# A change to a kernel

A Trainium2 kernel in Tile. Each change is traced through the code before it is run; then its result is given, and at the end why.

## The inputs

From the reference program:

~~~python
D_MODEL = 1024
BATCH = 1
SEQ = 256
DEPTH = 1
CHUNK = 64
Q_BLOCK = 128
POOL_WINDOWS = (2, 4, 8, 16)
N_POOL_GROUPS = len(POOL_WINDOWS)
POOL_GROUP_DIM = D_MODEL // 8
POOL_DIM = N_POOL_GROUPS * POOL_GROUP_DIM
N_HEADS = 8
HEAD_DIM = D_MODEL // 16
V_HEAD_DIM = 2 * HEAD_DIM
QK_DIM = N_HEADS * 2 * HEAD_DIM
V_DIM = N_HEADS * V_HEAD_DIM
IN_DIM = POOL_DIM + 2 * QK_DIM + V_DIM
D_FF = 4 * D_MODEL
N_BRANCHES = 2
EPS = 1e-6
GRID_W = 64
CTX_LEN = 256
MLA_HEADS = 8
MLA_NOPE = 64
MLA_ROPE = 32
MLA_QK = MLA_NOPE + MLA_ROPE
MLA_V = 64
Q_LORA = 384
KV_LORA = 256
NA_HEADS = 8
NA_DIM = 64
NA_WIN_H = 8
NA_WIN_W = 16
MIX_WIDTH = MLA_HEADS * MLA_V + NA_HEADS * NA_DIM
Q_COLS = Q_LORA + NA_HEADS * NA_DIM
KV_COLS = KV_LORA + MLA_ROPE + 2 * NA_HEADS * NA_DIM
N_GROUPS = 4
EXPERTS_PER_GROUP = 4
N_EXPERTS = N_GROUPS * EXPERTS_PER_GROUP
TOP_K_IN_GROUP = 2
D_EXPERT = 512
ROPE_THETA = 10000.0
NORM_EPS = 1e-6
MASK_VALUE = -1e30
_drawn_inputs = setup_inputs
def setup_inputs(seed=0):
    out = dict(first_inputs(seed))
    for name, value in second_inputs(seed + 1).items():
        if name != "x":
            out[name + "_2"] = value
    return out
def setup_inputs(seed=0):
    import zlib
    import numpy as np
    out = dict(_drawn_inputs(seed))
    spreads = {}
    factors = {'b_gate': 8.0,
     'ctx_2': 3.628,
     'b_mod_2': 5.407,
     'norm_attn_g_2': 8.0,
     'norm_ffn_g_2': 8.0,
     'q_a_norm_g_2': 8.0,
     'kv_a_norm_g_2': 8.0,
     'w_uq_2': 4.327,
     'na_rel_bias_2': 8.0,
     'b_router_group_2': 8.0,
     'b_router_expert_2': 31.8,
     'final_norm_g_2': 9.056}
    for name, (base, spread) in spreads.items():
        noise = np.random.default_rng([zlib.crc32(name.encode()), seed]).standard_normal(out[name].shape)
        drawn = base * np.exp(spread * noise) if base else spread * noise
        out[name] = __import__('jax').numpy.asarray(drawn.astype(out[name].dtype))
    for name, factor in factors.items():
        out[name] = (out[name] * factor).astype(out[name].dtype)
    return out
~~~

## The kernel

This version passes the check below. Parts that the changes do not touch are left out, as marked.

~~~python
import numpy as np
from contextlib import ExitStack, contextmanager
import concourse.bass as bass
import concourse.tile as tile
from concourse import bacc, mybir
from concourse._compat import with_exitstack
from concourse.bass_utils import run_bass_kernel_spmd
from concourse.masks import make_identity
F32 = mybir.dt.float32
F32R = mybir.dt.float32r
I32 = mybir.dt.int32
AF = mybir.ActivationFunctionType
OP = mybir.AluOpType
AX = mybir.AxisListType
PSUM = bass.MemoryType.PSUM
D = 1024
T = 256
H = 8
EPS = 1e-6
NEG = -1e30
LAMBDA_INIT = 0.2
SLOPES = [2.0 ** (-8.0 * (i + 1) / 8) for i in range(8)]
C_GMIX, C_BGATE, C_PSCALE, C_GFFN, C_GQ, C_GK, C_GSUB = 0, 8, 24, 28, 36, 37, 38
C_GATT, C_QA, C_KVA, C_C, C_CC = 39, 47, 50, 52, 60
C_BSH, C_BSC = 68, 76
NCOL = 84
FAR = 4096.0
CAP = 128.0
AHEAD_LOAD = 0
LAT_SFREE = 4.0
LAT_SQ = 2.2
LAT_RSTD = 4.5
LAT_K = 4.5
LAT_POOL = 4.5
LAT_NORM = 6.0
LAT_SM = 9.0
LAT_SPLIT = 3.0
# ... lines 38 to 43 left out
AHEAD_SPLIT = 300
CHAIN = 300
MM = 0.328
MODP = 0
MIXP = 1000
HEADP = 300
PREK = 1
PREO = 1
ACC2 = (0, 1, 5, 7)
TPB = ((4, 5), (4, 5), (4, 4), (4, 3))
MODW = 512
NAVB = 0
ROUTE = 3000
ROT = (None, 7, 12, 9, None, None, None, 0, 6, 3)
FFN_MOD = dict(enumerate(((0,), (1,), (16,), (2,), (3,), (17,), (4,), (5,), (18,), (6,), (7,), (19,), (20,), (21,), (22,), (23,))))
class Jobs:
    def __init__(self):
        self.clock = 0.0
        self.jobs = []
    def add(self, rank, gen):
        self.jobs.append([rank, self.clock, None, gen])
    def run(self):
        while self.jobs:
            ready = [j for j in self.jobs if j[1] <= self.clock and (j[2] is None or j[2]())]
            if not ready:
                self.clock = min(j[1] for j in self.jobs if j[1] > self.clock)
                continue
            job = min(ready, key=lambda j: j[0])
            try:
                step = next(job[3])
            except StopIteration:
                self.jobs.remove(job)
                continue
            cost, wait, cond = (step + (None,))[:3] if isinstance(step, tuple) else (step, 0.0, None)
            self.clock += cost
            job[1], job[2] = self.clock + wait, cond
@with_exitstack
def tile_two_blocks(ctx, tc, a, dbg=None, upto=99):
    nc = tc.nc
    consts = ctx.enter_context(tc.tile_pool(name="consts", bufs=1))
    act = ctx.enter_context(tc.tile_pool(name="act", bufs=1))
    wraw = ctx.enter_context(tc.tile_pool(name="wraw", bufs=4))
    whl = ctx.enter_context(tc.tile_pool(name="whl", bufs=4))
    wk = ctx.enter_context(tc.tile_pool(name="wk", bufs=2))
    dram = ctx.enter_context(tc.tile_pool(name="dram", bufs=1, space=bass.MemoryType.DRAM))
    pp = ctx.enter_context(tc.tile_pool(name="pp", bufs=1, space=PSUM))
    def big(slot, shape, dt, name):
        return act.tile(shape, dt, name=name, tag=f"B{slot}")
    def bank(i, name, dt=F32):
        return pp.tile([128, 512], dt, name=name, tag=f"P{i}")
    mm_i = [0]
    mm_banks = [(0, 1, 2)]
    def mmbank(name):
        b = mm_banks[0]
        mm_i[0] += 1
        return bank(b[mm_i[0] % len(b)], name)
    def dump(name, ap):
        if dbg is not None and name in dbg:
            nc.sync.dma_start(dbg[name], ap.bitcast(F32) if ap.dtype == F32R else ap)
    table = {"load": None, "uses": []}
    def order(later, earlier):
        tc.add_manual_dep(later, earlier.name, mybir.DependencyInfo(mybir.DependencyClass.NoSync,
                                                                    mybir.DependencyReason.DATA), reason="table order")
    def lut(*args, **kw):
        i = nc.scalar.activation(*args, **kw).ins
        if table["load"] is not None:
            order(i, table["load"])
        table["uses"].append(i)
        return i
    def use_table(name):
        i = nc.scalar.preload_act_table_set(name).ins
        for u in table["uses"]:
            order(i, u)
        table["load"] = i
        table["uses"] = []
    matmul, transpose = nc.tensor.matmul, nc.tensor.transpose
    def load(ap, shape=(128, 2048), slot=None):
        if slot is None:
            w = wraw.tile(list(shape), F32, name="w", tag="w")
        else:
            w = big(slot, list(shape), F32, "w")
        with tc.high_priority(offset=AHEAD_LOAD):
            nc.sync.dma_start(w, ap)
        return w
    early = []
    def split(src, n, after=None):
        hi = whl.tile([128, 1024], F32R, name="whi", tag="whi")[:, :n]
        lo = whl.tile([128, 1024], F32R, name="wlo", tag="wlo")[:, :n]
        with tc.high_priority(offset=AHEAD_SPLIT):
            i = nc.scalar.copy(hi, src).ins, nc.vector.tensor_sub(lo, src, hi).ins
            early[:] = [*early, *i][-4:]
        if after is not None:
            for n in range(2):
                order(i[n], after[n])
        return hi, lo
    def split_block(w, after=None):
        parts = [split(w[:, i * 1024:(i + 1) * 1024], 1024, after) for i in range(2)]
        def at(idx, width):
            o = idx * width
            g, r = divmod(o, 1024)
            return parts[g][0][:, r:r + width], parts[g][1][:, r:r + width]
        return at
    def mm3(out, w, x, start, stop):
        i = matmul(out, w[0], x[0], start=start, stop=False).ins
        matmul(out, w[0], x[1], start=False, stop=False)
        matmul(out, w[1], x[0], start=False, stop=stop)
        return i
    def dense_pair(wsrc, xs, name, kt=8, pb=None, raw=None):
        w = split_block(load(wsrc) if raw is None else raw)
        ps = (pb or mmbank(name))
        for m in range(2):
            for k in range(kt):
                hi, lo = w(k, 256)
                mm3(ps[:, m * 256:(m + 1) * 256], (hi[:, m * 128:(m + 1) * 128], lo[:, m * 128:(m + 1) * 128]),
                    (xs[0][:, k, :], xs[1][:, k, :]), k == 0, k == kt - 1)
        return ps
    def dense_steps(ps, w, xs, groups=(range(8),), width=256):
        n = 0
        for g in groups:
            for m in range(2):
                for k in g:
                    hi, lo = w(k, width)
                    o = ps[:, m * 256:(m + 1) * 256]
                    x = xs[0][:, k, :], xs[1][:, k, :]
                    c = slice(m * 128, (m + 1) * 128)
                    last = g is groups[-1] and k == g[-1]
                    matmul(o, hi[:, c], x[0], start=n == 0, stop=False, skip_group_check=True)
                    matmul(o, hi[:, c], x[1], start=False, stop=False, skip_group_check=True)
                    matmul(o, lo[:, c], x[0], start=False, stop=last, skip_group_check=True)
                    n += 1
                    yield MM
    use_table("silu_and_others")
    cols = consts.tile([128, NCOL], F32, name="cols")
    nc.sync.dma_start(cols, a["cols"])
    cs = consts.tile([128, 16], F32, name="cs")
    lut(cs, cols[:, C_C:C_C + 16], AF.Silu)
    use_table("natural_log_exp_and_others")
    xT = big(0, [128, 8, T], F32, "xT")
    first = wraw.tile([128, 2048], F32, name="w", tag="w")
    nc.sync.dma_start(xT[:, 0:2, :], a["xT"][:, 0:2, :])
    nc.sync.dma_start(first[:, 0:1024], a["w_in"][0][:, 0:1024])
    nc.sync.dma_start(xT[:, 2:4, :], a["xT"][:, 2:4, :])
    nc.sync.dma_start(xT[:, 4:6, :], a["xT"][:, 4:6, :])
    nc.sync.dma_start(first[:, 1024:2048], a["w_in"][0][:, 1024:2048])
    nc.sync.dma_start(xT[:, 6:8, :], a["xT"][:, 6:8, :])
    meanD = consts.tile([128, 1], F32, name="meanD")
    nc.gpsimd.memset(meanD, 1.0 / 1024)
    mean256 = consts.tile([128, 1], F32, name="mean256")
    nc.gpsimd.memset(mean256, 1.0 / 256)
    mean384 = consts.tile([128, 1], F32, name="mean384")
    nc.gpsimd.memset(mean384, 1.0 / 384)
    onesf = wk.tile([128, 128], F32, name="onesf", tag="nt", bufs=1)
    nc.gpsimd.memset(onesf, 1.0)
    ones_r = consts.tile([128, 128], F32R, name="ones_r")
    nc.vector.tensor_copy(ones_r, onesf)
    ones = ones_r.bitcast(F32)
    mean64 = consts.tile([128, 2], F32, name="mean64")
    nc.gpsimd.memset(mean64, 0.0)
    nc.gpsimd.memset(mean64[0:64, 0:1], 1.0 / 64)
    nc.gpsimd.memset(mean64[64:128, 1:2], 1.0 / 64)
    ident = consts.tile([128, 128], F32, name="ident")
    make_identity(nc, ident)
    dist = consts.tile([128, 384], F32, name="dist", tag="cA")
    pfix = consts.tile([128, 4, 16], F32, name="pfix", tag="cC")
    lam4 = consts.tile([128, 4], F32, name="lam4")
    neglam = lam4[:, 3:4]
    gq8 = consts.tile([128, 2], F32, name="gq8")
    def col(i, n=1):
        return cols[:, i:i + n]
    def small_inputs():
        nc.sync.dma_start(pfix, a["pfix"])
        nc.sync.dma_start(dist, a["dist"])
        lq = wk.tile([128, 256], F32, name="lq", tag="nt", bufs=1)
        nc.sync.dma_start(lq, a["lambda_qk"].to_broadcast([128, 256]))
        lscr = wk.tile([128, 64], F32, name="lscr", tag="am")
        nc.vector.tensor_tensor_reduce(out=lscr, in0=lq[:, 0:64], in1=lq[:, 64:128], scale=1.0, scalar=0.0,
# ... lines 220 to 222 left out
        lame = consts.tile([128, 2], F32, name="lame")
        lut(lame, lam4[:, 0:2], AF.Exp)
        nc.vector.tensor_sub(lam4[:, 2:3], lame[:, 1:2], lame[:, 0:1])
        nc.vector.tensor_scalar(lam4[:, 3:4], lam4[:, 2:3], -LAMBDA_INIT, None, op0=OP.add)
        nc.vector.tensor_scalar(gq8[:, 0:1], col(C_GQ), 0.125, None, op0=OP.mult)
        nc.vector.tensor_scalar(gq8[:, 1:2], col(C_GSUB), 1.0 - LAMBDA_INIT, None, op0=OP.mult)
    def scaled_split(hi, lo, src, gain):
        nc.scalar.activation(hi, src, AF.Copy, scale=gain)
        nc.vector.scalar_tensor_tensor(lo, src, gain, hi, op0=OP.mult, op1=OP.subtract)
    def copy_split(hi, lo, src):
        nc.scalar.copy(hi, src)
        nc.vector.tensor_sub(lo, src, hi)
    def small(n, name, bufs=2):
        return wk.tile([128, n], F32, name=name, tag=name, bufs=bufs)
    def rstd(out, v, n):
        y = small(16, "ry")[:, :n]
        t = small(16, "rt")[:, :n]
        lut(y, v, AF.Ln)
        e = lut(y, y, AF.Exp, scale=-0.5)
        nc.vector.tensor_mul(t, y, y)
        nc.vector.scalar_tensor_tensor(t, v, -0.5, t, op0=OP.mult, op1=OP.mult)
        nc.vector.scalar_tensor_tensor(out, t, 1.5, y, op0=OP.add, op1=OP.mult)
        return e
    def rstd_dve(out, v, n):
        y = small(4, "dy")[:, :n]
        t = small(4, "dt")[:, :n]
        nc.vector.tensor_scalar(y.bitcast(I32), v.bitcast(I32), 1, None, op0=OP.logical_shift_right)
        nc.vector.tensor_scalar(y.bitcast(I32), y.bitcast(I32), -1, 0x5f3759df, op0=OP.mult, op1=OP.add)
        for i in range(3):
            nc.vector.tensor_mul(t, y, y)
            nc.vector.scalar_tensor_tensor(t, v, -0.5, t, op0=OP.mult, op1=OP.mult)
            nc.vector.scalar_tensor_tensor(out if i == 2 else y, t, 1.5, y, op0=OP.add, op1=OP.mult)
    def squares(src):
        acc = None
        for p in range(4):
            sq = wk.tile([128, 2, T], F32, name="sq", tag="sq")
            nc.scalar.activation(sq, src[:, 2 * p:2 * p + 2, :], AF.Square)
            if acc is None:
                acc = wk.tile([128, T], F32, name="sqa", tag="ny")
                nc.vector.tensor_add(acc, sq[:, 0, :], sq[:, 1, :])
            else:
                nc.vector.tensor_add(sq[:, 0, :], sq[:, 0, :], sq[:, 1, :])
                nc.vector.tensor_add(acc, acc, sq[:, 0, :])
        return acc
    def mean_mm(ps, acc):
        for tb in range(2):
            matmul(ps[:, tb:tb + 1], acc[:, tb * 128:(tb + 1) * 128], meanD, start=True, stop=True)
    def rows_of_cols(ps, c):
        for tb in range(2):
            matmul(ps[:, tb * 128:(tb + 1) * 128], c[:, tb:tb + 1].to_broadcast([128, 128]), ident,
                             start=True, stop=True)
    macc = {}
    MOD_SLOT = {0: 5, 1: 6, 4: 7, 5: 8}
    @contextmanager
    def low_priority(n):
        p = tc.cur_priority
        tc.cur_priority = p + n
        yield
        tc.cur_priority = p + (tc.cur_priority - p - n)
# ... lines 282 to 302 left out
    def mod_sums(j):
# ... lines 304 to 320 left out
        parts = []
        for hf in range(2):
            f = slice(hf * 512, hf * 512 + 512)
            hi = wk.tile([128, 512], F32R, name="mhi", tag="ah")
            lo = wk.tile([128, 512], F32R, name="mlo", tag="al")
            copy_split(hi, lo, macc[j][:, f])
            parts.append((hi, lo))
        yield
        for hf in range(2):
            f = slice(hf * 512, hf * 512 + 512)
            ps = bank(7, "mod")
            matmul(ps, ones_r, parts[hf][0], start=True, stop=False)
            matmul(ps, ones_r, parts[hf][1], start=False, stop=True)
            if j == 4:
                nc.vector.scalar_tensor_tensor(a2row[:, f], ps, 1.0, a2row[:, f], op0=OP.add, op1=OP.mult)
            else:
                nc.scalar.copy(g2row[:, f], ps)
        yield
        if j == 4:
# ... lines 340 to 342 left out
            nc.vector.tensor_copy(a2col, ps[:, 0:8])
    xh = big(1, [128, 8, T], F32R, "xh")
    xl = big(2, [128, 8, T], F32R, "xl")
    for k in range(8):
        scaled_split(xh[:, k, :], xl[:, k, :], xT[:, k, :], col(C_GMIX + k))
    xs = (xh, xl)
    slot12 = big(12, [128, 2560], F32, "macc")
    kxb = slot12[:, 1024:1536]
    mse = consts.tile([128, 2], F32, name="mse")
    epsq = consts.tile([128, 2], F32, name="epsq")
    rcol = consts.tile([128, 2], F32, name="rcol")
    rb = consts.tile([128, T], F32, name="rb", tag="cB")
# ... lines 355 to 364 left out
    J = Jobs()
    done = set()
    ups = []
    def when(*names):
        return lambda: all(n in done for n in names)
    def stats():
        acc = squares(xT)
        yield 0, 9.0
        ms = bank(7, "ms")
        mean_mm(ms, acc)
        nc.vector.tensor_scalar(mse, ms[:, :2], EPS, None, op0=OP.add)
        nc.vector.tensor_scalar(epsq, mse, EPS, None, op0=OP.mult)
        rstd(rcol, mse, 2)
        yield 0.43, 2.0
        rb_ps = bank(7, "rb_ps")
        rows_of_cols(rb_ps, rcol)
        nc.vector.tensor_copy(rb, rb_ps[:, :T])
        small_inputs()
        yield 0.86, 0.5, when("u")
        for b in range(2):
            nc.vector.tensor_mul(upad[:, 2 * b:2 * b + 2, 16:], ups[b].rearrange("p (m t) -> p m t", m=2),
                                 rb.unsqueeze(1).to_broadcast([128, 2, T]))
        wg = big(11, [128, 2, 512], F32R, "wg")
        wgh, wgl = wg[:, 0], wg[:, 1]
        copy_split(wgh, wgl, load(a["w_grp"], (128, 512)))
        for g in range(4):
            yield 0, LAT_POOL
            pool_group(g, wgh, wgl)
            yield 0.35
    def pool_group(g, wgh, wgl):
# ... lines 395 to 397 left out
        while sh < w:
            nxt = wk.tile([128, 16 + T], F32, name="win", tag="sb0")
# ... lines 400 to 404 left out
        mixed = wk.tile([128, T], F32, name="pmix", tag="am")
        nc.vector.scalar_tensor_tensor(mixed, cur[:, 16:], 1.0 / w, upad[:, g, 16:], op0=OP.mult,
                                       op1=OP.subtract)
        mh = wk.tile([128, T], F32R, name="pmh", tag="ah")
        ml = wk.tile([128, T], F32R, name="pml", tag="al")
# ... lines 410 to 415 left out
        ps = mmbank("v")
# ... lines 417 to 427 left out
    def gate_block(g):
        half, j = divmod(g, 4)
        if gates[half] is None:
            gates[half] = big(10 + half, [128, 8, T], F32, "gate")
        ps = mmbank("gate")
        yield from dense_steps(ps, split_block(load(a["w_gate"][g])), xs)
        nc.vector.tensor_mul(gates[half][:, 2 * j:2 * j + 2, :], ps.rearrange("p (m t) -> p m t", m=2),
                             rb.unsqueeze(1).to_broadcast([128, 2, T]))
    pair = {}
    def qk_block(p, n):
        if n == 0:
            pair[p] = {"qk": big(5 + p % 2, [128, 4, 512], F32R, "qk"), "st": bank(7, "st"), "heads": 0}
        s = pair[p]
        w = split_block(load(a["w_in"][(2, 6)[n] + p]))
        ps = mmbank("q") if n == 0 else bank(2, "k")
        yield from dense_steps(ps, w, xs)
        sq = wk.tile([128, 512], F32, name="sq", tag="sq")
        nc.scalar.activation(sq, ps, AF.Square)
        if n == 0:
            scaled_split(s["qk"][:, 0, :], s["qk"][:, 1, :], ps, gq8[:, 0:1])
        J.add(1, qk_stats(p, n, sq, ps))
    def qk_stats(p, n, sq, ps):
# ... lines 450 to 470 left out
        kn = wk.tile([128, 512], F32, name="kn", tag="ny")
        nc.vector.scalar_tensor_tensor(kn, ps, col(C_GK), kxb, op0=OP.mult, op1=OP.mult)
# ... lines 473 to 476 left out
    PARTS = ((0, 128), (128, 256))
    s_free = [0.0]
    def head_lane(j):
        for p in range(4):
            yield 0, 0, when(("qk", p))
            yield 0, max(0.0, s_free[0] - J.clock)
            yield from head(p, j)
    def head(p, j):
# ... lines 485 to 496 left out
        for i in range(2):
# ... lines 498 to 500 left out
            bias = wk.tile([128, 384], F32, name="bias", tag="nt", bufs=1)
            st = wk.tile([128, 384], F32, name="sbias", tag=f"sb{i}")
# ... lines 503 to 527 left out
        am = wk.tile([128, 384], F32, name="am", tag="am")
# ... lines 529 to 536 left out
        ah = wk.tile([128, 384], F32R, name="ah", tag="ah")
        al = wk.tile([128, 384], F32R, name="al", tag="al")
# ... lines 539 to 552 left out
    def heads_norm(p):
# ... lines 554 to 558 left out
        on = wk.tile([128, 512], F32, name="on", tag="ny")
# ... lines 560 to 602 left out
    ml = big(4, [128, 8, T], F32R, "mergel")
    def run(gen):
        for _ in gen:
            pass
    wbp = None
    for p in range(4):
# ... lines 609 to 619 left out
        t1 = wk.tile([128, 512], F32, name="nt", tag="nt", bufs=1)
        t2 = wk.tile([128, 512], F32, name="sq", tag="sq")
        y = wk.tile([128, 512], F32, name="ny", tag="ny")
# ... lines 623 to 630 left out
    LATE = (range(6), range(6, 8))
    x1 = big(9, [128, 8, T], F32, "x1")
# ... lines 633 to 635 left out
        ps = mmbank("wo")
        run(dense_steps(ps, split_block(load(a["w_out"][p])), (mh, ml), LATE))
        x1p = x1[:, 2 * p:2 * p + 2, :].rearrange("p m t -> p (m t)")
# ... lines 639 to 641 left out
    r2 = consts.tile([128, T], F32, name="r2", tag="cB")
    def ffn_stats():
        acc = squares(x1)
        yield
        ms2 = bank(7, "ms2")
        mean_mm(ms2, acc)
        r2c = small(2, "mr")
        nc.vector.tensor_scalar(r2c, ms2[:, :2], EPS, None, op0=OP.add)
        nc.vector.reciprocal(r2c, r2c)
        yield
        r2_ps = bank(7, "r2_ps")
        rows_of_cols(r2_ps, r2c)
        nc.vector.tensor_copy(r2, r2_ps[:, :T])
    mcols = consts.tile([128, 64], F32, name="mcols", tag="cC")
# ... lines 656 to 660 left out
    def take(*shape):
        n = int(np.prod(shape))
        r = route[:, route_at[0]:route_at[0] + n]
        route_at[0] += n
        if len(shape) == 2:
            r = r.rearrange("p (a b) -> p a b", a=shape[0])
        elif len(shape) == 3:
            r = r.rearrange("p (a b c) -> p a b c", a=shape[0], b=shape[1])
        return r
# ... lines 670 to 673 left out
    def modulated(src, n, his, los, banks):
        acc = squares(src)
        yield
        ps = bank(banks[0], "ms")
        mean_mm(ps, acc)
        v = small(2, "mv")
        nc.vector.tensor_scalar(v, ps[:, :2], EPS, None, op0=OP.add)
        r = small(2, "mr")
        rstd(r, v, 2)
        yield
        ps = bank(banks[1], "mrow")
        rows_of_cols(ps, r)
        rrow = wk.tile([128, T], F32, name="rrow", tag="nt", bufs=1)
        nc.scalar.copy(rrow, ps[:, :T])
        for p in range(4):
            t = wk.tile([128, 2, T], F32, name="modt", tag="ny")
            f = wk.tile([128, 2, T], F32, name="modf", tag="am")
            nc.vector.tensor_mul(t, src[:, 2 * p:2 * p + 2, :], rrow.unsqueeze(1).to_broadcast([128, 2, T]))
            for m in range(2):
                k = 2 * p + m
                nc.scalar.activation(f[:, m, :], t[:, m, :], AF.Identity, bias=mcol[:, 2 * n, k:k + 1],
                                     scale=mcol[:, 2 * n + 1, k:k + 1])
            copy_split(his[:, 2 * p:2 * p + 2, :], los[:, 2 * p:2 * p + 2, :], f)
    ctx_state = {}
    def context():
        ctxT = big(3, [128, 8, T], F32, "ctxT")
        nc.sync.dma_start(ctxT, a["ctxT"])
        yield
        ch = big(4, [128, 8, T], F32R, "ch")
        cl = big(5, [128, 8, T], F32R, "cl")
        ctx_state["hc"] = (ch, cl)
        yield from modulated(ctxT, 1, ch, cl, (7, 7))
    plan = {0: [ffn_stats()], 1: [mod_sums(2)], 3: [mod_sums(3)], 6: [mod_sums(0)], 12: [mod_sums(1)], 11: [context()],
            13: [mod_sums(4)], 16: [mod_sums(5)]}
    live = []
    dn = [bank(3 + i, "dn") for i in range(4)]
    for s in range(17):
        if s < 16:
            ps = mmbank("up")
            run(dense_steps(ps, split_block(load(a["w_up"][s])), (fh, fl), LATE if s == 0 else (range(8),)))
            hr = wk.tile([128, 512], F32, name="ny", tag="ny")
            nc.scalar.activation(hr, ps, AF.Relu)
            hs = wk.tile([128, 512], F32, name="hs", tag="nt", bufs=1)
            nc.scalar.activation(hs, hr, AF.Square)
            hh = wk.tile([128, 512], F32R, name="hh", tag="sb0")
            hl = wk.tile([128, 512], F32R, name="hl", tag="sb1")
            copy_split(hh, hl, hs)
            nxt = (hh, hl)
        if s > 0:
            w = split_block(load(a["w_down"][s - 1]))
            for kk in range(2):
                hi, lo = w(kk, 1024)
                for m in range(8):
                    o = dn[m // 2][:, (m % 2) * 256:(m % 2 + 1) * 256]
                    start = s == 1 and kk == 0 and m % 2 == 0
                    stop = s == 16 and kk == 1
                    wh_, wl_ = hi[:, m * 128:(m + 1) * 128], lo[:, m * 128:(m + 1) * 128]
                    ah_, al_ = cur[0][:, kk * 256:(kk + 1) * 256], cur[1][:, kk * 256:(kk + 1) * 256]
                    for n, (u, v) in enumerate(((wh_, ah_), (wh_, al_), (wl_, ah_))):
                        matmul(o, u, v, start=start and n == 0, stop=stop and n == 2, skip_group_check=True)
        cur = nxt
        for i in FFN_MOD.get(s, ()):
            mod_block(i)
        live += plan.get(s, [])
        for g in list(live):
            if next(g, "end") == "end":
                live.remove(g)
    x1b = big(0, [128, 8, T], F32, "x1b")
    for p in range(4):
        t1 = wk.tile([128, 512], F32, name="nt", tag="nt", bufs=1)
        nc.vector.tensor_mul(t1.rearrange("p (m t) -> p m t", m=2), dn[p].rearrange("p (m t) -> p m t", m=2),
                             r2.unsqueeze(1).to_broadcast([128, 2, T]))
        nc.vector.tensor_add(x1b[:, 2 * p:2 * p + 2, :].rearrange("p m t -> p (m t)"), t1,
                             x1[:, 2 * p:2 * p + 2, :].rearrange("p m t -> p (m t)"))
    dump("x1b", x1b)
    mm_banks[0] = (0, 1)
    hxh = big(1, [128, 8, T], F32R, "hxh")
# ... lines 751 to 753 left out
    x1d = dram.tile([128, 8, T], F32, name="x1d")
    nc.scalar.dma_start(x1d, x1b)
    rope = consts.tile([128, 3, T], F32, name="rope", tag="cA")
    nc.scalar.dma_start(rope, a["rope"])
    foldf = wk.tile([128, 2, 128], F32, name="foldf", tag="sq")
    nc.scalar.dma_start(foldf, a["fold"])
    fold = consts.tile([128, 2, 128], F32R, name="fold", tag="cB")
    nc.vector.tensor_copy(fold, foldf)
    J = Jobs()
    done.clear()
    def tokens():
        g = modulated(x1b, 0, hxh, hxl, (7, 2))
        next(g)
        yield 0, 8.5
        next(g)
        yield 0.43, 1.8
        run(g)
        done.add("hx")
        yield 0.86
    nav = [big(7, [128, 4, 512], F32R, "navh"), big(8, [128, 4, 512], F32R, "navl")]
    def na_values():
        wv = [split_block(load(a["w_in2"][4 + b])) for b in range(2)]
        for n in range(2):
            if n == 1:
                yield 0, 3.0, when("hx")
            for b in range(2):
                ps = mmbank("nav")
                for tb in range(2):
                    for k in range(8):
                        mm3(ps[:, tb * 256:(tb + 1) * 256],
                            (srcs[n][0][:, k, tb * 128:(tb + 1) * 128], srcs[n][1][:, k, tb * 128:(tb + 1) * 128]),
                            wv[b](k, 256), k == 0, k == 7)
                        yield MM
                d = [v[:, 2 * n:2 * n + 2, b * 256:(b + 1) * 256] for v in nav]
                copy_split(d[0], d[1], ps.rearrange("p (t c) -> p t c", t=2))
    def proj(ps, w, c0, n, kt=8, width=256, x=None, koff=0):
        x = srcs[n] if x is None else x
        for k in range(kt):
            hi, lo = w(koff + k, width)
            mm3(ps, (hi[:, c0:c0 + 128], lo[:, c0:c0 + 128]), (x[0][:, k, :], x[1][:, k, :]), k == 0, k == kt - 1)
            yield MM
    def na_pair(p):
        w = split_block(load(a["w_in2"][p]))
        nb = load(a["na_bias"][p])
        t = big((3, 6)[p % 2], [128, 3, 512], F32R, "napair")
        psk = mmbank("nak")
        for n in range(2):
            yield from proj(psk[:, n * 256:(n + 1) * 256], w, 0, n)
        copy_split(t[:, 0, :], t[:, 1, :], psk)
        psq = mmbank("naq")[:, :T]
        yield from proj(psq, w, 128, 1)
        qh, ql = t[:, 2, 0:256], t[:, 2, 256:512]
        nc.scalar.activation(qh, psq, AF.Copy, scale=0.125)
        nc.vector.scalar_tensor_tensor(ql, psq, 0.125, qh, op0=OP.mult, op1=OP.subtract)
        J.add(0, ready(("na", p), 1.2))
        pair["na", p] = (qh, ql), (t[:, 0, :], t[:, 1, :]), nb
    def ready(name, wait):
        yield 0, wait
        done.add(name)
    def softmax_pv(name, qs, k, v, e, o, bias=None, scales=None, tb2=(4, 5)):
        ps = []
        for qb in range(2):
# ... lines 816 to 819 left out
            p = wk.tile([128, 512], F32, name="p", tag=("sb0", "sq")[qb])
# ... lines 821 to 837 left out
        for kp2 in range(2):
# ... lines 839 to 843 left out
            ph = wk.tile([128, 512], F32R, name="ph", tag=("ah", "sb1")[kp2])
            pl = wk.tile([128, 512], F32R, name="pl", tag=("al", "am")[kp2])
# ... lines 846 to 854 left out
    def pair_out(kind, p, j):
        def o():
            if (kind, p) not in late:
                late[kind, p] = bank(6, "o2")[0:64, :]
            return late[kind, p][:, j * 256:(j + 1) * 256]
        return o
    def head_end(kind, p, j):
        if kind not in late:
            late[kind] = big(0 if kind == "na" else 6, [128, 2, 4, T], F32R, "oT")
        r = slice(64 * j, 64 * j + 64)
        with tc.high_priority(offset=HEADP):
            copy_split(late[kind][r, 0, p, :], late[kind][r, 1, p, :], late[kind, p][:, j * 256:(j + 1) * 256])
        done.add((kind, "out", p, j))
    def lane(j):
# ... lines 869 to 886 left out
                                  scales=[rq[:, qb:qb + 1] for qb in range(2)], tb2=TPB[p])
            head_end("ml", p, j)
    kvn = big(9, [128, 2, 2, 512], F32R, "kvn")
    qkr = big(12, [128, 2560], F32R, "qkr")
    qlat = qkr[:, 0:1536].rearrange("p (n m t) -> p n m t", n=2, m=3)
    kr = qkr[:, 1536:2560].rearrange("p (n t) -> p n t", n=2)
    rq = consts.tile([128, 2], F32, name="rq")
    q2ms = consts.tile([128, 2], F32, name="q2ms")
    vm = []
    kp = []
    whead = {}
    def kv_lat(n, w):
        ps = mmbank("kvl")
        for m in range(2):
            yield from proj(ps[:, m * 256:(m + 1) * 256], w, m * 128, n)
        J.add(1, kv_norm(n, ps))
    def kv_norm(n, ps):
        sq = wk.tile([128, 512], F32, name="sqk", tag="nt", bufs=1)
        nc.scalar.activation(sq, ps, AF.Square)
        yield 0, 1.2
        st = bank(7, "kvst")
        for m in range(2):
            for tb in range(2):
                c = m * 256 + tb * 128
                matmul(st[:, tb:tb + 1], sq[:, c:c + 128], mean256, start=(m == 0 and tb == 0), stop=(m == 1),
                       skip_group_check=True)
        v = small(2, "mv")
        nc.vector.tensor_scalar(v, st[:, :2], EPS, None, op0=OP.add)
        r = small(2, "mr")
        rstd(r, v, 2)
        yield 0.86, 2.0
        rows_of_cols(st[:, 256:512], r)
        rrow = wk.tile([128, T], F32, name="rrow", tag="nt", bufs=1)
        nc.scalar.copy(rrow, st[:, 256:512])
        y = wk.tile([128, 2, T], F32, name="kvy", tag="ny")
        for m in range(2):
            nc.vector.scalar_tensor_tensor(y[:, m, :], ps[:, m * 256:(m + 1) * 256], col(C_KVA + m), rrow,
                                           op0=OP.mult, op1=OP.mult)
        t = slice(n * 256, (n + 1) * 256)
        copy_split(kvn[:, 0, :, t], kvn[:, 1, :, t], y)
        yield 0.86, 2.5
        done.add(("kv", n))
    def rope_q2():
        w = split_block(load(a["w_in2"][7]))
        ps = mmbank("kr")
        for n in range(2):
            yield from proj(ps[:, n * 256:(n + 1) * 256], w, 0, n)
        t = wk.tile([128, 512], F32, name="krt", tag="nt", bufs=1)
        nc.scalar.copy(t[:, 0:256], ps[:, 0:256])
        nc.vector.tensor_mul(t[:, 256:512], ps[:, 256:512], rope[:, 2, :])
        th = wk.tile([128, 512], F32R, name="krh", tag="ny")
        tl = wk.tile([128, 512], F32R, name="krl", tag="ny")
        copy_split(th, tl, t)
        q2 = mmbank("q2")[:, :T]
        yield from proj(q2, w, 128, 1)
        ps = mmbank("kr2")
        for n, f in ((0, 1), (1, 0)):
            c = slice(n * 256, (n + 1) * 256)
            matmul(ps[:, c], fold[:, f, :], th[:, c], start=True, stop=False)
            matmul(ps[:, c], fold[:, f, :], tl[:, c], start=False, stop=True)
        q_part(2, q2)
        copy_split(kr[:, 0, :], kr[:, 1, :], ps)
        yield 0.43
        yield from q_stats((2,))
    qsq = {}
    def q_part(m, ps):
        qsq[m] = wk.tile([128, T], F32, name="qsq", tag=("nt", "ny", "ny")[m], bufs=(1, None, None)[m])
        nc.scalar.activation(qsq[m], ps, AF.Square)
        scaled_split(qlat[:, 0, m, :], qlat[:, 1, m, :], ps, col(C_QA + m))
    def q_stats(ms):
        st = bank(7, "qst")
        for n, m in enumerate(ms):
            for tb in range(2):
                matmul(st[:, tb:tb + 1], qsq[m][:, tb * 128:(tb + 1) * 128], mean384, start=(n == 0 and tb == 0),
                       stop=(n == len(ms) - 1), skip_group_check=True)
        yield 0.43 * len(ms)
        if len(ms) == 1:
            nc.vector.tensor_scalar(q2ms, st[:, :2], EPS, None, op0=OP.add)
            return
        v = small(2, "mv")
        nc.vector.tensor_add(v, st[:, :2], q2ms)
        rstd(rq, v, 2)
        nc.vector.tensor_scalar(rq, rq, 96.0 ** -0.5, None, op0=OP.mult)
    def q_lat():
        w = split_block(load(a["w_in2"][8]))
        ps = mmbank("ql")
        for m in range(2):
            yield from proj(ps[:, m * 256:(m + 1) * 256], w, m * 128, 1)
            q_part(m, ps[:, m * 256:(m + 1) * 256])
    def ml_values():
        vm.extend([big(1, [128, 4, 512], F32R, "vmh"), big(2, [128, 4, 512], F32R, "vml")])
        wuvh, wuvl = split(load(a["w_uv"], (128, 1024)), 1024)
        for kb in range(4):
            ps = mmbank("vm")
            c = slice(kb * 128, (kb + 1) * 128)
            for k in range(2):
                mm3(ps, (kvn[:, 0, k, c], kvn[:, 1, k, c]),
                    (wuvh[:, k * 512:(k + 1) * 512], wuvl[:, k * 512:(k + 1) * 512]), k == 0, k == 1)
                yield 0.65
            copy_split(vm[0][:, kb, :], vm[1][:, kb, :], ps)
        done.add("vm")
    def ml_rotary():
        kp.extend([big(4, [128, 2, 2, 512], F32R, "kp0"), big(5, [128, 2, 2, 512], F32R, "kp1")])
        for b in range(2):
            for e in range(2):
                r = slice(64, 128) if e == 0 else slice(0, 64)
                nc.scalar.copy(kp[b][r, 0, e, :], kr[r, 0, :])
                nc.vector.tensor_copy(kp[b][r, 1, e, :], kr[r, 1, :])
    def mla_pair(p):
        if p % 2 == 0:
            whead[0] = split_block(load(a["w_head"][p // 2]))
        hi, lo = whead[0](p % 2, 1024)
        psq = mmbank("mq")
        for e in range(2):
            for k in range(3):
                o = k * 256 + e * 128
                mm3(psq[:, e * 256:(e + 1) * 256], (hi[:, o:o + 128], lo[:, o:o + 128]),
                    (qlat[:, 0, k, :], qlat[:, 1, k, :]), k == 0, k == 2)
                yield MM
        qf = wk.tile([128, 512], F32, name="qf", tag="ny")
        nc.vector.tensor_mul(qf.rearrange("p (e t) -> p e t", e=2), psq.rearrange("p (e t) -> p e t", e=2),
                             rope[:, 0:2, :])
        qt = big((3, 8)[p % 2], [128, 2, 512], F32R, "mq")
        qh, ql = qt[:, 0, :], qt[:, 1, :]
        copy_split(qh, ql, qf)
        psk = mmbank("mk")
        for k in range(2):
            o = 768 + k * 128
            mm3(psk, (hi[:, o:o + 128], lo[:, o:o + 128]), (kvn[:, 0, k, :], kvn[:, 1, k, :]), k == 0, k == 1)
            yield 0.65
        t = kp[p % 2]
        for e in range(2):
            r = slice(e * 64, e * 64 + 64)
            copy_split(t[r, 0, e, :], t[r, 1, e, :], psk[r, :])
        pair["ml", p] = qh, ql, t
        J.add(0, ready(("ml", p), 2.5))
    def feed2():
        yield from na_values()
        yield from na_pair(0)
        w = split_block(load(a["w_in2"][6]))
        yield from kv_lat(0, w)
        yield from na_pair(1)
        yield from kv_lat(1, w)
        yield 0, 0, when(("na", 0, 0), ("na", 0, 1))
        yield from na_pair(2)
        yield from rope_q2()
        yield 0, 0, when(("na", 1, 0), ("na", 1, 1))
        yield from na_pair(3)
        yield from q_lat()
        yield 0, 0, when(("kv", 0), ("kv", 1))
        yield from ml_values()
        yield from q_stats((0, 1))
        ml_rotary()
        yield 0, 0, when(("na", 2, 0), ("na", 2, 1))
        yield from mla_pair(0)
        yield 0, 0, when(("na", "out", 3, 0), ("na", "out", 3, 1))
        yield from mla_pair(1)
        for p in (2, 3):
            yield 0, 0, when(("ml", p - 2, 0), ("ml", p - 2, 1))
            yield from mla_pair(p)
        yield from mixed()
    def rest():
        for g in live:
            for _ in g:
                yield 0.86, 1.0
# ... lines 1052 to 1058 left out
    def tables():
        yield 0, 0, when(("na", 1, 0))
        nc.vector.tensor_mul(wra, wr, a2col.unsqueeze(2).to_broadcast([128, 8, 20]))
        ps = bank(7, "rb")
        for k in range(8):
            matmul(ps[:, 0:20], sh2col[:, k:k + 1].to_broadcast([128, 128]), wr[:, k, :], start=(k == 0), stop=(k == 7))
        nc.vector.tensor_add(br, br, ps[:, 0:20])
        yield 0.9
    raw_i = [0]
    first, pre = [], []
    def eload(ap):
        k = raw_i[0]
        raw_i[0] += 1
        return load(ap, slot=ROT[k % len(ROT)])
    acc2 = []
    wo_w = {}
    def mixed_tile(k, m):
        if m % 2 == 0 and len(acc2) < 4:
            acc2.append(bank(ACC2[m // 2], "wo2"))
        oT = late["na"] if k >= 4 else late["ml"]
        hi, lo = wo_w[k // 2](k % 2, 1024)
        c = slice(m * 128, (m + 1) * 128)
        o = acc2[m // 2][:, (m % 2) * 256:(m % 2 + 1) * 256]
        x = oT[:, 0, k % 4, :], oT[:, 1, k % 4, :]
        matmul(o, hi[:, c], x[0], start=k == 4 and m % 2 == 0, stop=False, skip_group_check=True)
        matmul(o, hi[:, c], x[1], start=False, stop=False, skip_group_check=True)
        return matmul(o, lo[:, c], x[0], start=False, stop=k == 3, skip_group_check=True).ins
# ... lines 1086 to 1108 left out
    beforef = wk.tile([128, 128], F32, name="beforef", tag="ny")
    nc.scalar.dma_start(beforef, a["before"])
    before = consts.tile([128, 128], F32R, name="before", tag="cA")
# ... lines 1112 to 1114 left out
    x2d = dram.tile([T, D], F32, name="x2d")
# ... lines 1116 to 1119 left out
    with tc.high_priority(offset=ROUTE + 500):
        for m in range(8):
            product = mixed_tile(3, m)
    for p in range(4):
        with tc.high_priority(offset=ROUTE):
# ... lines 1125 to 1133 left out
            for tb in range(2):
                sq = wk.tile([128, 256], F32, name="sqx", tag="sq")
# ... lines 1136 to 1143 left out
        t = wk.tile([128, 2, 256], F32, name="x2a", tag="am")
# ... lines 1145 to 1148 left out
        x2 = wk.tile([128, 2, 256], F32, name="x2", tag="al")
# ... lines 1150 to 1153 left out
    r2h = consts.tile([128, 2], F32R, name="r2h")
    r2l = take(2)
    L = take(2, 20)
    with tc.high_priority(offset=ROUTE):
# ... lines 1158 to 1162 left out
    def sequence(*groups):
        for g, n in zip(groups[:-1], groups[1:]):
            for later in n:
                for earlier in g:
                    order(later, earlier)
    with tc.high_priority(offset=ROUTE):
        logits = [nc.vector.scalar_tensor_tensor(L[:, tb, :], lg[:, tb * 32:tb * 32 + 20], r2x[:, tb:tb + 1], br,
                                                 op0=OP.mult, op1=OP.add).ins for tb in range(2)]
    def b4(ap, n=4):
        return ap.unsqueeze(2).to_broadcast([128, 2, n])
    idx8 = rt[:, 0:4].unsqueeze(1).to_broadcast([128, 2, 4])
    def first_max(oh, v, m):
        eq = take(2, 4)
        mi = take(2)
        nc.vector.reduce_max(m, v, axis=AX.X)
        nc.vector.tensor_tensor(eq, v, b4(m), op=OP.is_equal)
        nc.vector.tensor_mul(eq, eq, idx8)
        nc.vector.tensor_reduce(mi, eq, axis=AX.X, op=OP.min)
        return nc.vector.tensor_tensor(oh, idx8, b4(mi), op=OP.is_equal).ins
    gl = L[:, :, 0:4]
    ohr = consts.tile([128, 2, 4], F32R, name="ohr")
# ... lines 1184 to 1187 left out
    with tc.high_priority(offset=ROUTE):
# ... lines 1189 to 1237 left out
    most = consts.tile([128, 1], I32, name="most")
    def experts(part):
        use_table("silu_and_others")
        at = take(2)
        tgt = take(2)
        iota = wk.tile([128, 512], F32, name="iota", tag="ny")
        nc.scalar.dma_start(iota, a["iota"])
        S = []
        SR = []
        with tc.high_priority(offset=ROUTE):
# ... lines 1248 to 1250 left out
            for r in (r2h.bitcast(F32), r2l):
                for tb in range(2):
                    t = wk.tile([128, 512], F32R, name="S", tag=f"sb{tb}")
# ... lines 1254 to 1268 left out
        XG = [[], []]
        for d in range(8):
# ... lines 1271 to 1280 left out
            with tc.high_priority(offset=ROUTE):
                nc.scalar.activation(hi, ps, AF.Identity, bias=sh2col[:, d:d + 1])
                XL = nc.vector.scalar_tensor_tensor(lo, ps, sh2col[:, d:d + 1], hi, op0=OP.add, op1=OP.subtract).ins
        for tb in range(2):
            t = wk.tile([128, 512], F32, name="S1", tag=("ah", "al")[tb])
# ... lines 1286 to 1296 left out
        idx = consts.tile([128, 4], I32, name="idx", tag="idx")
        nc.vector.tensor_scalar(idx, fi, -1.0, rt[:, 10:11], op0=OP.mult, op1=OP.add)
        z = {}
        def residual(g):
            if g % 2 == 0:
                z["pair"] = big(2, [128, 2, D], F32, "z")
            z[g] = z["pair"][:, g % 2, :]
            nc.gpsimd.memset(z[g], 0.0)
            nc.gpsimd.indirect_dma_start(out=z[g], out_offset=None, in_=x2d[:, :],
                                         in_offset=bass.IndirectOffsetOnAxis(ap=idx[:, g:g + 1], axis=0),
                                         bounds_check=T - 1, oob_is_err=False)
# ... lines 1308 to 1323 left out
        def hidden(e):
            g, i = divmod(e, 4)
            sg = wk.tile([128, 512], F32, name="sg", tag="ny")
            lut(sg, gu_banks[e, 0], AF.Silu)
            h = wk.tile([128, 512], F32, name="h", tag="am")
# ... lines 1329 to 1335 left out
            th = wk.tile([128, 512], F32R, name="th", tag="ah")
            tl = wk.tile([128, 512], F32R, name="tl", tag="al")
# ... lines 1338 to 1354 left out
        def finish(g):
            with tc.high_priority(offset=CHAIN):
                finish_rows(g)
        def finish_rows(g):
            zz = z[g]
            mz = take(4)
            for hf in range(2):
                f = slice(hf * 512, hf * 512 + 512)
                t = wk.tile([128, 512], F32, name="zt", tag="ny")
                nc.vector.tensor_mul(t, ybank[g][hf], g2row[:, f])
                added = nc.vector.tensor_add(zz[:, f], zz[:, f], t).ins
                sq = wk.tile([128, 512], F32, name="sqz", tag="sq")
# ... lines 1367 to 1395 left out
def kernel(**inputs):
    arrays = layout(inputs)
    nc = bacc.Bacc("TRN2", target_bir_lowering=False, num_devices=1)
    aps = {n: nc.dram_tensor(n, v.shape, F32, kind="ExternalInput").ap() for n, v in arrays.items()}
    aps["out"] = nc.dram_tensor("out", (T, D), F32, kind="ExternalOutput").ap()
    with tile.TileContext(nc) as tc:
        tile_two_blocks(tc, aps)
    r = run_bass_kernel_spmd(nc, [arrays], core_ids=[0])
    return r.results[0]["out"].reshape(1, T, D)
def cols_of(v):
    v = np.ascontiguousarray(v).reshape(-1)
    return v.reshape(-1, 128).T
def blocks(w, width):
    K, M = w.shape
    return np.ascontiguousarray(
        w.reshape(K // 128, 128, M // width, width).transpose(2, 1, 0, 3).reshape(M // width, 128, -1))
# ... lines 1412 to 1418 left out
    parts = [i["g_mix"][0], i["b_gate"][0], i["pool_scale"][0], i["g_ffn"][0], gq, gk, i["g_sub"][0],
             i["norm_attn_g_2"][0], i["q_a_norm_g_2"][0], i["kv_a_norm_g_2"][0], i["c_2"][0], i["c_ctx_2"],
             i["b_mod_2"][0, :2 * D]]
# ... lines 1422 to 1446 left out
    q_lat, na_q, kv_lat, kr, na_k, na_v = np.split(w, np.cumsum([384, 512, 256, 32, 512]), axis=1)
# ... lines 1448 to 1452 left out
    nope, r1, r2 = uq[:, :, :64], uq[:, :, 64:80], uq[:, :, 80:]
# ... lines 1454 to 1508 left out
~~~

## The check

Each version is built for the chip and then run in the instruction-level simulator with its race detector on. The run must end, and the outputs must be finite and agree with the reference within bounds. A version can fail by a data race, a semaphore race, a deadlock, NaN or inf, wrong values, a read of memory that it has not written, or a refusal by the build. The simulator fills memory that was never written with NaN and refuses most reads of bytes that still belong to an earlier tile. Tile gives a tile its slot at its first write; tiles of one tag take their slots in the order in which the code first writes them, while other ready work may be reordered; a deadlock over slots is found when the kernel is built.

## Change 1, to the kernel above

~~~diff
--- before.py
+++ after.py
@@ -48,7 +48,9 @@
 MIXP = 1000
 HEADP = 300
 PREK = 1
-PREO = 1
+XDVE = 4
+WARM = 30
+X1P = 3000
 ACC2 = (0, 1, 5, 7)
 TPB = ((4, 5), (4, 5), (4, 4), (4, 3))
 MODW = 512
@@ -177,7 +179,6 @@
     nc.sync.dma_start(cols, a["cols"])
     cs = consts.tile([128, 16], F32, name="cs")
     lut(cs, cols[:, C_C:C_C + 16], AF.Silu)
-    use_table("natural_log_exp_and_others")
     xT = big(0, [128, 8, T], F32, "xT")
     first = wraw.tile([128, 2048], F32, name="w", tag="w")
     nc.sync.dma_start(xT[:, 0:2, :], a["xT"][:, 0:2, :])
@@ -203,6 +204,9 @@
     nc.gpsimd.memset(mean64[64:128, 1:2], 1.0 / 64)
     ident = consts.tile([128, 128], F32, name="ident")
     make_identity(nc, ident)
+    warm = bank(7, "warm")
+    for _ in range(WARM):
+        nc.tensor.matmul(warm[:, 0:128], ones_r, ones_r, start=True, stop=True)
     dist = consts.tile([128, 384], F32, name="dist", tag="cA")
     pfix = consts.tile([128, 4, 16], F32, name="pfix", tag="cC")
     lam4 = consts.tile([128, 4], F32, name="lam4")
@@ -344,7 +348,12 @@
     xh = big(1, [128, 8, T], F32R, "xh")
     xl = big(2, [128, 8, T], F32R, "xl")
     for k in range(8):
-        scaled_split(xh[:, k, :], xl[:, k, :], xT[:, k, :], col(C_GMIX + k))
+        if k < XDVE:
+            g = col(C_GMIX + k)
+            nc.vector.tensor_scalar(xh[:, k, :], xT[:, k, :], g, None, op0=OP.mult)
+            nc.vector.scalar_tensor_tensor(xl[:, k, :], xT[:, k, :], g, xh[:, k, :], op0=OP.mult, op1=OP.subtract)
+        else:
+            scaled_split(xh[:, k, :], xl[:, k, :], xT[:, k, :], col(C_GMIX + k))
     xs = (xh, xl)
     slot12 = big(12, [128, 2560], F32, "macc")
     kxb = slot12[:, 1024:1536]
@@ -369,6 +378,7 @@
         return lambda: all(n in done for n in names)
     def stats():
         acc = squares(xT)
+        use_table("natural_log_exp_and_others")
         yield 0, 9.0
         ms = bank(7, "ms")
         mean_mm(ms, acc)
@@ -739,12 +749,11 @@
             if next(g, "end") == "end":
                 live.remove(g)
     x1b = big(0, [128, 8, T], F32, "x1b")
-    for p in range(4):
-        t1 = wk.tile([128, 512], F32, name="nt", tag="nt", bufs=1)
-        nc.vector.tensor_mul(t1.rearrange("p (m t) -> p m t", m=2), dn[p].rearrange("p (m t) -> p m t", m=2),
-                             r2.unsqueeze(1).to_broadcast([128, 2, T]))
-        nc.vector.tensor_add(x1b[:, 2 * p:2 * p + 2, :].rearrange("p m t -> p (m t)"), t1,
-                             x1[:, 2 * p:2 * p + 2, :].rearrange("p m t -> p (m t)"))
+    with tc.high_priority(offset=X1P):
+        for p in range(4):
+            x1p = x1b[:, 2 * p:2 * p + 2, :]
+            nc.vector.tensor_mul(x1p, dn[p].rearrange("p (m t) -> p m t", m=2), r2.unsqueeze(1).to_broadcast([128, 2, T]))
+            nc.vector.tensor_add(x1p, x1p, x1[:, 2 * p:2 * p + 2, :])
     dump("x1b", x1b)
     mm_banks[0] = (0, 1)
     hxh = big(1, [128, 8, T], F32R, "hxh")
@@ -763,18 +772,23 @@
     done.clear()
     def tokens():
         g = modulated(x1b, 0, hxh, hxl, (7, 2))
-        next(g)
+        with tc.high_priority(offset=X1P):
+            next(g)
         yield 0, 8.5
-        next(g)
+        with tc.high_priority(offset=X1P):
+            next(g)
         yield 0.43, 1.8
-        run(g)
+        with tc.high_priority(offset=X1P):
+            run(g)
         done.add("hx")
         yield 0.86
     nav = [big(7, [128, 4, 512], F32R, "navh"), big(8, [128, 4, 512], F32R, "navl")]
     def na_values():
         wv = [split_block(load(a["w_in2"][4 + b])) for b in range(2)]
+        yield
         for n in range(2):
             if n == 1:
+                yield "context"
                 yield 0, 3.0, when("hx")
             for b in range(2):
                 ps = mmbank("nav")
@@ -887,14 +901,22 @@
                                   scales=[rq[:, qb:qb + 1] for qb in range(2)], tb2=TPB[p])
             head_end("ml", p, j)
     kvn = big(9, [128, 2, 2, 512], F32R, "kvn")
-    qkr = big(12, [128, 2560], F32R, "qkr")
-    qlat = qkr[:, 0:1536].rearrange("p (n m t) -> p n m t", n=2, m=3)
-    kr = qkr[:, 1536:2560].rearrange("p (n t) -> p n t", n=2)
+    lat = {}
     rq = consts.tile([128, 2], F32, name="rq")
     q2ms = consts.tile([128, 2], F32, name="q2ms")
     vm = []
     kp = []
     whead = {}
+    def split_aside(w, slots):
+        parts = []
+        for i in range(2):
+            t = big(slots[i], [128, 2048 if slots[i] != 12 else 2560], F32R, "aside")
+            copy_split(t[:, 0:1024], t[:, 1024:2048], w[:, i * 1024:(i + 1) * 1024])
+            parts.append(t)
+        def at(idx, width):
+            g, r = divmod(idx * width, 1024)
+            return parts[g][:, r:r + width], parts[g][:, 1024 + r:1024 + r + width]
+        return at
     def kv_lat(n, w):
         ps = mmbank("kvl")
         for m in range(2):
@@ -927,6 +949,9 @@
         yield 0.86, 2.5
         done.add(("kv", n))
     def rope_q2():
+        qkr = big(12, [128, 2560], F32R, "qkr")
+        lat["q"] = qkr[:, 0:1536].rearrange("p (n m t) -> p n m t", n=2, m=3)
+        lat["kr"] = kr = qkr[:, 1536:2560].rearrange("p (n t) -> p n t", n=2)
         w = split_block(load(a["w_in2"][7]))
         ps = mmbank("kr")
         for n in range(2):
@@ -952,7 +977,7 @@
     def q_part(m, ps):
         qsq[m] = wk.tile([128, T], F32, name="qsq", tag=("nt", "ny", "ny")[m], bufs=(1, None, None)[m])
         nc.scalar.activation(qsq[m], ps, AF.Square)
-        scaled_split(qlat[:, 0, m, :], qlat[:, 1, m, :], ps, col(C_QA + m))
+        scaled_split(lat["q"][:, 0, m, :], lat["q"][:, 1, m, :], ps, col(C_QA + m))
     def q_stats(ms):
         st = bank(7, "qst")
         for n, m in enumerate(ms):
@@ -990,8 +1015,8 @@
         for b in range(2):
             for e in range(2):
                 r = slice(64, 128) if e == 0 else slice(0, 64)
-                nc.scalar.copy(kp[b][r, 0, e, :], kr[r, 0, :])
-                nc.vector.tensor_copy(kp[b][r, 1, e, :], kr[r, 1, :])
+                nc.scalar.copy(kp[b][r, 0, e, :], lat["kr"][r, 0, :])
+                nc.vector.tensor_copy(kp[b][r, 1, e, :], lat["kr"][r, 1, :])
     def mla_pair(p):
         if p % 2 == 0:
             whead[0] = split_block(load(a["w_head"][p // 2]))
@@ -1001,7 +1026,7 @@
             for k in range(3):
                 o = k * 256 + e * 128
                 mm3(psq[:, e * 256:(e + 1) * 256], (hi[:, o:o + 128], lo[:, o:o + 128]),
-                    (qlat[:, 0, k, :], qlat[:, 1, k, :]), k == 0, k == 2)
+                    (lat["q"][:, 0, k, :], lat["q"][:, 1, k, :]), k == 0, k == 2)
                 yield MM
         qf = wk.tile([128, 512], F32, name="qf", tag="ny")
         nc.vector.tensor_mul(qf.rearrange("p (e t) -> p e t", e=2), psq.rearrange("p (e t) -> p e t", e=2),
@@ -1021,10 +1046,16 @@
         pair["ml", p] = qh, ql, t
         J.add(0, ready(("ml", p), 2.5))
     def feed2():
-        yield from na_values()
+        v = na_values()
+        next(v)
+        w = split_aside(load(a["w_in2"][6]), (6, 12))
+        for s in v:
+            if s == "context":
+                yield from kv_lat(0, w)
+            else:
+                yield s
         yield from na_pair(0)
-        w = split_block(load(a["w_in2"][6]))
-        yield from kv_lat(0, w)
+        yield from kv_lat(1, w)
         yield from na_pair(1)
         yield from kv_lat(1, w)
         yield 0, 0, when(("na", 0, 0), ("na", 0, 1))
~~~

### Trace

1. The hunks, in order.
- Constants: `PREO` goes; `XDVE`, `WARM` and `X1P` arrive.
- The early `use_table("natural_log_exp_and_others")` moves into `stats()`, after `squares(xT)`.
- `warm = bank(7, "warm")` takes thirty 128-column matmuls on `ones_r`, tag P7.
- For k = 0..3, `xh` and `xl` (B1, B2) are written on the Vector engine alone.
- `x1b` (B0) is written in place, without `t1` (tag nt), at raised priority.
- `tokens()` runs `modulated` at raised priority.
- `na_values` gains two yields, a bare one and `"context"`.
- `qkr` (B12) is now created in `rope_q2`, reached through `lat["q"]` and `lat["kr"]`.
- `split_aside` creates two "aside" tiles, in B6 and B12.
- `feed2` drives `na_values` by hand, and its `kv_lat` calls move.

2. Constants. No printed line uses `PREO`. Whether an unprinted line does cannot be settled here. `XDVE`, `WARM` and `X1P` are defined at module level ahead of use.

3. Warm-up. `ones_r` is written by `nc.vector.tensor_copy(ones_r, onesf)` before the loop, so each matmul has a tracked dependency on that copy. The output is 128 fp32 columns, 512 bytes of one 2 KiB bank, and each matmul has `start=True, stop=True`. The next P7 tile starts its own groups, and per the Trainium skill's PSUM page a first matmul clears the written bits over the bank for the quadrants it covers. The bank is never read, so its release depends only on the 30 matmuls. Closed.

4. Table move. Is a Silu, Ln or Exp left under the wrong set? `lut(cs, ..., AF.Silu)` is recorded in `uses`, and the later `use_table` orders the new load behind it. The printed `rstd` and `small_inputs` in `stats()` come after that load, and `lut` adds an edge from the load. `AF.Square` and `AF.Copy` now run under the silu set. The Trainium skill's ScalarE page says a back-end pass puts in a load before every activation that needs one. The lines of `qk_stats` are partly left out and are not guessed at.

5. `xh`/`xl` for k < 4. `tensor_scalar(xh[:, k, :], xT[:, k, :], g, None, op0=OP.mult)` has one SBUF tensor and one [128,1] scalar. The next instruction reads `xT`, `g` and `xh`, all starting at partition 0, so the two-quadrant hazard does not arise. The read of `xh` after its write is a tracked dependency, which Tile orders. Closed for k = 0, 3, and for 4..7 through `scaled_split` as before.

6. `x1b`. For p = 0, `x1p` is channels 0:2. The product has one PSUM input, `dn[0]`, and one SBUF input, `r2`; the add then reads `x1p` and `x1` and writes `x1p` at identical addresses. Shapes are [128,2,256] throughout. p = 3 covers channels 6:8, so all of `x1b` is written before `modulated` reads it. Raised priority alters order among ready work, not dependencies. Closed.

7. `na_values` as a generator. `next(v)` runs to the bare `yield`, with `wv[0]` and `wv[1]` split: four whi and four wlo tiles, filling whl's four slots per tag. `split_aside` therefore avoids that pool: each part holds hi in `t[:, 0:1024]` and lo in `t[:, 1024:2048]`, and `at(idx, 256)` for idx 0..3 reads part 0 and 4..7 part 1. For idx = 7, divmod(1792, 1024) gives g = 1, r = 768, ending at 1024, inside hi. Correct. The string `"context"` is consumed in `feed2` and never reaches `Jobs.run`.

8. `qkr` moved. `lat` is filled at the head of `rope_q2`, before `q_part(2, q2)`. `q_lat`, `ml_rotary` and `mla_pair` all come later in `feed2`. B12 goes from aside to `qkr`, whose first write is in `q_part` at the end of `rope_q2`. No read precedes its name. Closed.

9. `feed2` order after the change: `kv_lat(0, w)` at the context point; `na_pair(0)`; `kv_lat(1, w)`; `na_pair(1)`; then the unchanged line `yield from kv_lat(1, w)` again. The second call for n = 1 repeats work. Does it only waste time? On values alone, it would write the same numbers into `kvn[:, :, :, 256:512]`, and `done` is a set. The question is where `w` still lives.

10. `w` part 0 is the aside tile in tag B6. `na_pair(1)` has `t = big((3, 6)[p % 2], ...)`, hence B6 for p = 1. Act has `bufs=1`, so there is one slot. `napair` gets its slot at its first write, `copy_split(t[:, 0, :], t[:, 1, :], psk)`. It must wait for the release of the aside tile, which depends on all that tile's accessors, including the second `kv_lat(1, w)` matmuls reading `w(k, 256)` for k = 0..3.

11. Could those matmuls be scheduled ahead of the copy, since ready work may be reordered? They need an output bank. `mm_banks[0] = (0, 1)`, and the mmbank calls run: `psk` takes one bank, say P0; `psq` takes P1; `ps = mmbank("kvl")` takes P0 again. Each tag has one slot (`pp` has `bufs=1`). The kvl tile's first write needs `psk` released, and `psk` is released only after `copy_split(t[:, 0, :], t[:, 1, :], psk)`.

12. Would interleaved mmbank calls by another job break the circle? If parity shifts so that kvl falls on P1, it follows `psq`, whose readers are `nc.scalar.activation(qh, psq, ...)` and the subtraction into `ql`. Both write `t`, in the same B6 tile. So either bank leads back to B6.

13. The cycle: napair's first write waits for the aside tile's release; that release waits for the second kvl matmuls; those wait for P0 (or P1); that bank waits for the copy into napair. No order of ready work opens it, because every edge is a slot release or a data dependency. The first `kv_lat(1, w)`, before `na_pair(1)`, does not suffer this: its bank follows `na_pair(0)`, whose tile is in B3.

14. Other slots, briefly. Aside part 1 in B12 is followed by `qkr` in `rope_q2`, after the second call's matmuls in code order, so it would free itself. `kvn` in B9 waits only for `x1`, last read in the `x1b` adds.

15. Weighing. The one certain fault is the leftover second `kv_lat(1, w)`, which holds B6 past `na_pair(1)` while needing a PSUM bank that only `na_pair(1)`'s copies free. It does not depend on timing and is met while slots are assigned, before any value is computed. Doubts about left-out lines rank below it. The forecast is a slot deadlock found at build.

Verdict before the run: it deadlocks (chance of passing: 4 in 100).

### Result

The version deadlocked.

~~~text
DeadlockException: Deadlock detected!
Tile w_8200 (needed by I-8201, InstDMACopy from kernel.py::128) is waiting for a slot of tag 'B7' of pool 'act' (bufs=1); all of that tag's slots are held by navh_5442.
Tile w_8245 (needed by I-8246, InstDMACopy from kernel.py::128) is waiting for a slot of tag 'B9' of pool 'act' (bufs=1); all of that tag's slots are held by kvn_5444.
Tile kvl_6084 (needed by I-6085, InstMatmult from kernel.py::149) is waiting for a slot of tag 'P1' of pool 'pp' (bufs=1); all of that tag's slots are held by nak_5980.
Tile napair_5979 (needed by I-6055, InstTensorCopy from kernel.py::237) is waiting for a slot of tag 'B6' of pool 'act' (bufs=1); all of that tag's slots are held by aside_5496.
Tile nak_6224 (needed by I-6225, InstMatmult from kernel.py::149) is waiting for a slot of tag 'P0' of pool 'pp' (bufs=1); all of that tag's slots are held by naq_6057.
Tile whi_6617 (needed by I-6619, InstTensorCopy from kernel.py::135) is waiting for a slot of tag 'whi' (without tag= or offset=, a tile's tag is its name) of pool 'whl' (bufs=4); all of that tag's slots are held by whi_6213, whi_6217, whi_6408, whi_6412.
Tile w_6797 (needed by I-6798, InstDMACopy from kernel.py::128) is waiting for a slot of tag 'w' (without tag= or offset=, a tile's tag is its name) of pool 'wraw' (bufs=4); all of that tag's slots are held by w_5977, w_6221, w_6615, w_6625.
Tile w_8335 (needed by I-8336, InstDMACopy from kernel.py::128) is waiting for a slot of tag 'B0' of pool 'act' (bufs=1); all of that tag's slots are held by oT_6340.
If the tiles on a line above must be live at the same time, raise bufs= for their tag or give some of them another tag.
  line 1432, in kernel: with tile.TileContext(nc) as tc:
~~~

## Trying a fix

Step 13 found this cycle: napair_5979 waits in B6 for aside_5496, and kvl_6084 waits in P1 for nak_5980 (P1, where step 11 supposed P0). A repair can drop the repeated `kv_lat(1, w)` after `na_pair(1)`; the earlier call already supplies `kvn`.

~~~diff
--- before.py
+++ after.py
@@ -1058,5 +1058,4 @@
         yield from kv_lat(1, w)
         yield from na_pair(1)
-        yield from kv_lat(1, w)
         yield 0, 0, when(("na", 0, 0), ("na", 0, 1))
         yield from na_pair(2)
~~~

With the repeat gone, the last reads of the aside tiles precede `na_pair(1)`, so B6 frees before its copy. The `mmbank` calls through `na_pair(1)` number ten, as in the kernel before the change, so later bank parity is restored. Tracing reached the context's exit, so names resolve. The remaining risk is a later slot cycle or race hidden by this one, perhaps from the earlier `kv_norm(0, ps)` sharing nt, ny and P7 with `tokens`; it looks small. Chance of passing: 84 in 100.

The patched version passed the check.

The run confirms that deleting the repeat cures the fault for the check; the patched version was not run on a chip. It adds no order and gives up repeated work alone: the aside split and the early context projection stay. One count in the forecast is wrong: "through `na_pair(1)` number ten" holds for the patched version, but the kernel before the change makes nine by then, and ten after its `kv_lat(1, w)`.

## Why change 1 failed

The rule, from the check and the message: a tile gets its slot at its first write, and a one-slot tag is refilled only after its holder's release, which waits for every access to the holder. In the kernel before the change, `kv_lat(1, w)` also stood after `na_pair(1)`, but `w` came from `split_block`, whose halves lie in `whl`, outside B6.

On a chip. The build stops while the instructions are being ordered, so no program exists and nothing reaches a chip.

The trace in hindsight. The forecast of a slot deadlock was right, and steps 9 to 13 decided it. One assumption did not hold: step 11 has "say P0; `psq` takes P1; `ps = mmbank("kvl")` takes P0 again", and the message shows the two banks swapped. The circle is unchanged, since the kvl tile still follows `psk` in its bank; the case of step 12, in which it follows `psq`, did not arise. Step 12 also concludes too much with "So either bank leads back to B6": a call by another job between those for `psk` and `psq` would put the kvl tile behind that job's tile, which need not wait for B6. Step 2 left unseen uses of `PREO` open and step 4 left `qk_stats` open; the patched version leaves both points as they are and passes, so neither makes the check fail. Step 4 also has `AF.Square` and `AF.Copy` run under the silu set, but `squares` and `scaled_split` do not go through `lut`, so no printed edge holds them ahead of the new load. No second fault showed.

To carry over. When an operand moves from a rotating pool into a one-slot tag, list every later reader of it, including old calls left in place, and check that none comes after another tile's first write to that tag while needing a slot or a result that must itself wait for that write.
